# A change to a kernel

A Trainium2 kernel in raw Bass. Each change is traced through the code before it is run; then its result is given, and at the end why.

## The inputs

From the reference program:

~~~python
D_MODEL = 1024
BATCH = 1
SEQ = 1024
DEPTH = 1
DEC_BATCH = 8
DEC_SEQ = 4
PAST_LEN = 8192
PAGE_SIZE = 128
DN_HEADS = 4
DN_DK = 128
DN_DV = 128
DN_CONV = 4
DN_CHUNK = 64
GLA_HEADS = 4
GLA_DK = 64
GLA_DV = 128
GLA_GATE_RANK = 16
GLA_TAU = 16.0
GLA_CHUNK = 64
CONF_DIM = 512
CONF_WIDTH = 31
N_EXPERTS = 64
TOP_K = 8
N_GROUPS = 8
TOPK_GROUPS = 4
EXPERT_FF = 256
SHARED_FF = 256
ROUTE_SCALE = 2.5
MOE_BLOCK = 128
N_BRANCH = 3
BRANCH_DIM = 512
EPS = 1e-6
DN_QK = DN_HEADS * DN_DK
DN_V = DN_HEADS * DN_DV
DN_CONV_CH = 2 * DN_QK + DN_V
GLA_QK = GLA_HEADS * GLA_DK
GLA_V = GLA_HEADS * GLA_DV
IN_SIZES = (DN_CONV_CH, DN_V, DN_HEADS, DN_HEADS, GLA_QK, GLA_QK, GLA_V, GLA_V, GLA_GATE_RANK, 2 * CONF_DIM, N_BRANCH * D_MODEL)
IN_TOTAL = DN_CONV_CH + DN_V + 2 * DN_HEADS + 2 * GLA_QK + 2 * GLA_V + GLA_GATE_RANK + 2 * CONF_DIM + N_BRANCH * D_MODEL
kernel_name = "hybrid_deltanet_gla_conformer_moe_step"
F32 = jnp.float32
~~~

The reference program's inputs, by name, type and shape:

~~~text
x_prompt: float32 [1, 1024, 1024]
x_sample: float32 [8, 4, 1024]
state_delta: float32 [1, 8, 4, 128, 128]
state_delta_conv: float32 [1, 8, 3, 1536]
state_gla: float32 [1, 8, 4, 64, 128]
state_conv: float32 [1, 8, 30, 512]
c_prompt: float32 [1, 1024]
c_sample: float32 [8, 1024]
ada_w: float32 [1, 1024, 6144]
ada_b: float32 [1, 6144]
norm_mix_w: float32 [1, 1024]
w_in: float32 [1, 1024, 7704]
dn_conv_w: float32 [1, 4, 1536]
dn_A_log: float32 [1, 4]
dn_dt_bias: float32 [1, 4]
dn_norm_w: float32 [1, 128]
gla_gate_w: float32 [1, 16, 256]
gla_gate_b: float32 [1, 256]
gla_norm_w: float32 [1, 128]
conf_dw_w: float32 [1, 31, 512]
conf_dw_b: float32 [1, 512]
conf_ln_w: float32 [1, 512]
conf_ln_b: float32 [1, 512]
w_branch: float32 [1, 3, 512, 1024]
w_out: float32 [1, 1024, 1024]
norm_ffn_w: float32 [1, 1024]
router_w: float32 [1, 1024, 64]
router_bias: float32 [1, 64]
exp_w_gate: float32 [1, 64, 1024, 256]
exp_w_up: float32 [1, 64, 1024, 256]
exp_w_down: float32 [1, 64, 256, 1024]
sh_w_gate: float32 [1, 1024, 256]
sh_w_up: float32 [1, 1024, 256]
sh_w_down: float32 [1, 256, 1024]
final_norm_w: float32 [1024]
~~~

## The kernel

This version passes the check below. Parts that the changes do not touch are left out, as marked.

~~~python
from contextlib import ExitStack
import concourse.bass as bass
from concourse import mybir
F32 = mybir.dt.float32
ACT = mybir.ActivationFunctionType
ALU = mybir.AluOpType
AX = mybir.AxisListType
P = 128
D = 1024
KT = D // P
SEQ = 1024
SB, SL = 8, 4
NS = SB * SL
T = SEQ + NS
NCH = 3
CW = T // NCH
C = 128
NC = SEQ // C
H = 4
LEVELS = 7
DNK, DNC = 3, 12
GDK = 64
CFK, CFC = 30, 4
NSEQ = 1 + SB
E_N, FF = 64, 256
EPS = 1e-6
COL = dict(qkv=0, z=1536, ba=2048, gqk=2056, gv=2568, gr=3080, glr=3592, conf=3608, br=4632)
RB, RG, RT, RE = 0, 32, 64, 96
PRM = {}
# ... lines 30 to 32 left out
    PRM[_name] = _at
    _at += _n
N_PRM = _at
WORK = 17920
class Area:
    def __init__(self, ap):
        self.ap, self.at, self.size = ap, 0, ap.shape[1]
    def take(self, *shape):
        n = 1
        for s in shape:
            n *= s
        piece = self.ap[:, self.at:self.at + n]
        self.at += n
        assert self.at <= self.size, (self.at, self.size)
        if len(shape) == 1:
            return piece
        names = "abcd"[:len(shape)]
        return piece.rearrange(f"p ({' '.join(names)}) -> p {' '.join(names)}", **dict(zip(names, shape)))
class Steps:
    def __init__(self, eng, sem):
        self.eng, self.sem, self.n, self.base = eng, sem, 0, 0
    def loop(self, i, per):
        self.base, self.first, self.per = self.n + i * per, self.n, per
        self.n = 0
    def end(self, count):
        assert self.n == self.per, (self.n, self.per)
        self.n, self.base = self.first + self.per * count, 0
    def done(self, ins):
        ins.then_inc(self.sem, 1)
        self.n += 1
    def wait(self):
        self.eng.wait_ge(self.sem, self.base + self.n)
    def __call__(self, ins):
        self.done(ins)
        self.wait()
def chunks(ap):
    return ap.rearrange("p (c w) -> p c w", c=NCH)
# ... lines 70 to 75 stand in the diff
    return ap[:, SEQ:T].rearrange("p (s l) -> p s l", l=SL)
class Core:
    def __init__(self, nc, ctx, a):
# ... lines 79 to 81 left out
        self.xT = sb("xT", KT, T)
        self.x_keep = nc.dram_tensor("x_keep", (P, KT * T), F32, kind="Internal").ap()
        self.big = sb("big", 12 * T + WORK + KT * T)
        self.oT = self.big[:, 0:12 * T].rearrange("p (a b) -> p a b", b=T)
        self.work = self.big[:, 12 * T:12 * T + WORK]
        self.hT = self.big[:, 12 * T + WORK:].rearrange("p (a b) -> p a b", b=T)
        self.ident = sb("ident", P)
        self.ones = sb("ones", P)
# ... lines 90 to 97 left out
        self.prm = sb("prm", P)
        self.mod = sb("mod", 6 * KT, NSEQ)
        self.ps = ctx.enter_context(nc.psum_tensor("ps", [P, 8, 512], F32))
    def sem(self, name):
        self.sems.append(self.nc.alloc_semaphore(name))
        return self.sems[-1]
    def fresh_semaphores(self):
        self.nc.all_engine_barrier()
        self.nc.clear_and_free_semaphores(self.sems)
        self.nc.all_engine_barrier()
# ... lines 108 to 159 stand in the diff
            g.memset(k.pair[:, :, :], 0.0)
            g.memset(k.causal[:, :], 1.0)
            g.memset(k.causal_s[:, :], 1.0)
# ... lines 163 to 165 left out
            st(g.memset(k.ones[:, :], 1.0))
# ... lines 167 to 181 left out
            cs = k.causal_s[:, :].rearrange("p (b r) -> p b r", r=SL)
# ... lines 183 to 194 left out
            g.affine_select(out=k.inseq[:, :], in_=k.inseq[:, :], compare_op=ALU.is_ge, fill=0.0, base=SL - 1,
                            pattern=[[SL, SB]], channel_multiplier=-1)
            for h in range(H):
                for n, r in enumerate((RG + h, RB + h, RE + h)):
                    g.tensor_copy(k.pick[:, 3 * h + n, :], bcast(k.ident[:, r:r + 1], P))
            for j in range(8):
                ins = g.tensor_copy(k.pick8[0:8, j, :], bcast(k.ident[0:8, j:j + 1], P))
            ins.then_inc(consts_done, 1)
# ... lines 203 to 278 stand in the diff
    sq = w.take(2, T)
    rstd = w.take(T)
    squared, summed, rooted = k.sem(tag + "_squared"), k.sem(tag + "_summed"), k.sem(tag + "_rooted")
    scaled, normed, dstep = k.sem(tag + "_mean"), k.sem(tag + "_normed"), k.sem(tag + "_dve_step")
    with nc.Block() as block:
        @block.sync
        def _(sp):
            first_loads(sp)
        @block.scalar
        def _(act):
            for j in range(KT):
                if j >= 2:
                    act.wait_ge(summed, j - 1)
                act.activation(sq[:, j % 2, :], k.xT[:, j, :], ACT.Square).then_inc(squared, 1)
            act.wait_ge(scaled, 1)
            act.activation(rstd[:, :], rstd[:, :], ACT.Sqrt).then_inc(rooted, 1)
            for j in range(KT):
                act.wait_ge(normed, j + 1)
                act.activation(k.hT[:, j, 0:SEQ], k.hT[:, j, 0:SEQ], ACT.Identity, scale=k.mod[:, (slot + 1) * KT + j, 0:1],
                               bias=k.mod[:, slot * KT + j, 0:1])
        @block.tensor
        def _(pe):
            for j in range(KT):
                pe.wait_ge(squared, j + 1)
                for c in range(NCH):
                    ins = pe.matmul(ps[:, c, 0:CW], k.ones[:, :], sq[:, j % 2, c * CW:(c + 1) * CW],
                                    start=(j == 0), stop=(j == KT - 1))
                ins.then_inc(summed, 1)
        @block.vector
        def _(v):
            st = Steps(v, dstep)
            v.wait_ge(summed, KT)
            v.tensor_scalar(chunks(rstd), ps[:, 0:NCH, 0:CW], 1.0 / D, EPS, ALU.mult, ALU.add).then_inc(scaled, 1)
            v.wait_ge(rooted, 1)
            st(v.reciprocal(rstd[:, :], rstd[:, :]))
            for j in range(KT):
                v.tensor_tensor(k.hT[:, j, :], k.xT[:, j, :], rstd[:, :], ALU.mult).then_inc(normed, 1)
            v.wait_ge(normed, KT)
            scale = k.mod[:, (slot + 1) * KT:(slot + 2) * KT, 1:NSEQ]
            s = k.hT[:, :, SEQ:T].rearrange("p k (s l) -> p k s l", l=SL)
            st(v.tensor_tensor(s, s, bcast(scale.unsqueeze(3), KT, SB, SL), ALU.mult))
            v.tensor_tensor(s, s, bcast(k.mod[:, slot * KT:(slot + 1) * KT, 1:NSEQ].unsqueeze(3), KT, SB, SL), ALU.add)
def delta_project(k):
    nc, a, ps = k.nc, k.a, k.ps
    w = Area(k.work[:, :])
    k.qkv = w.take(DNC, T)
    k.low = w.take(T)
    NT9 = NC + 1
    k.gcol, k.Gcol, k.eG, k.eLast, k.coef, k.kdec, k.inv_k, k.sum_q = (w.take(NT9, H) for _ in range(8))
    k.work_after_qkv = w.at
    acc = w.take(2, T)
    tails = w.take(DNC, DNK * NSEQ)
    wsm, head, same = w.take(KT, 24), w.take(12), w.take(NS)
    ba, xa, ea, beta = w.take(NT9, 2 * H), w.take(NT9, H), w.take(NT9, H), w.take(NT9, H)
    spare = Area(k.oT[:, 4:12, :].rearrange("p a b -> p (a b)"))
    ring = spare.take(2, KT, 256)
    cin = spare.take(2, DNK + T)
# ... lines 336 to 343 stand in the diff
    w_loaded = [k.sem(f"qkv_w_loaded{s}") for s in range(2)]
    filled = [k.sem(f"qkv_filled{u}") for u in range(2)]
    emptied = [k.sem(f"qkv_emptied{u}") for u in range(2)]
    conv_done = [k.sem(f"qkv_conv_done{u}") for u in range(2)]
    silu_done, dstep, astep = k.sem("qkv_silu_done"), k.sem("qkv_dve_step"), k.sem("qkv_act_step")
# ... lines 349 to 355 stand in the diff
    squared, sq_summed, sums_ready, roots_done = (k.sem("dn_" + x) for x in ("squared", "sq_summed", "sums_ready", "roots_done"))
    NBQ, NBK = DNC // 2, 2 * H // 2
    def first_loads(sp):
        for at, c0, n in ((0, COL["ba"], 2 * H), (2 * H, COL["glr"], 16)):
            sp.dma_start(wsm[:, :, at:at + n], win[:, :, c0:c0 + n]).then_inc(small_loaded, 16)
        sp.dma_start(head[0:1, 0:H], a["dn_dt_bias"]).then_inc(small_loaded, 16)
        sp.dma_start(head[0:1, H:2 * H], a["dn_A_log"]).then_inc(small_loaded, 16)
        for s in range(2):
# ... lines 364 to 378 stand in the diff
                         tails_rows[32:32 + SB * DNK, :]).then_inc(stored, 16)
            sp.wait_ge(stored, 32)
            sp.wait_ge(x_kept, 16)
        @block.tensor
        def _(pe):
            pe.wait_ge(st_loaded, 32)
            for t in range(DNC):
                pe.transpose(ps[:, 6, t * SB * DNK:(t + 1) * SB * DNK], prev_in[0:SB * DNK, t * P:(t + 1) * P],
                             k.ident[0:SB * DNK, 0:SB * DNK])
            pe.transpose(ps[:, 7, 0:4 * DNC], taps_in, k.ident[64:64 + 4 * DNC, 64:64 + 4 * DNC]).then_inc(st_turned, 1)
            pe.wait_ge(small_loaded, 64)
            for c in range(NCH):
                for j in range(KT):
# ... lines 392 to 405 stand in the diff
                        for j in range(KT):
# ... lines 407 to 416 stand in the diff
            pe.matmul(ps[:, 6, 320:320 + NC * H], k.ones[:, :], flat[:, 0:NC * H], start=True, stop=True)
# ... lines 418 to 424 stand in the diff
                        n = P if t < NC else NS
                        at = (x // H) * NT9 * H + t * H + x % H
                        ins = pe.matmul(ps[0:n, 7, at:at + 1], sq[:, x % 4, t * C:t * C + n], k.ones[:, 0:1], start=True, stop=True)
                    ins.then_inc(sq_summed, 1)
            pe.wait_ge(conv_done[0], NBQ + 1)
            pe.wait_ge(conv_done[1], NBQ + 1)
            pe.wait_ge(emptied[0], NBQ + 1)
            pe.wait_ge(emptied[1], NBQ + 1)
# ... lines 433 to 438 left out
        def _(act):
            st = Steps(act, astep)
            act.sem_inc(silu_done, 2)
            act.activation(cin[:, 0, 0:DNK], k.ones[:, 0:DNK], ACT.Copy, scale=0.0).then_inc(emptied[0], 1)
            act.wait_ge(small_done, 1)
            act.activation(chunks(k.low[0:24, :]), ps[0:24, 3:6, 0:CW], ACT.Copy).then_inc(small_copied, 1)
            act.activation(cin[:, 1, 0:DNK], k.ones[:, 0:DNK], ACT.Copy, scale=0.0).then_inc(emptied[1], 1)
            act.wait_ge(st_copied, 2)
            act.wait_ge(gate_in, 1)
            st(act.activation(ea[:, :, :], ea[:, :, :], ACT.Exp, scale=-1.0))
            act.activation(head[:, 2 * H:3 * H], head[:, H:2 * H], ACT.Exp)
            act.activation(beta[:, :, :], ba[:, :, 0:H], ACT.Sigmoid).then_inc(gate_exp, 1)
            act.activation(ea[:, :, :], ea[:, :, :], ACT.Ln, bias=1.0).then_inc(gate_ln, 1)
            def evacuate(i):
                for u in range(2):
# ... lines 454 to 469 stand in the diff
                if b == NBK:
                    act.wait_ge(G_copied, 1)
                    act.activation(k.eG[:, :, :], k.Gcol[:, :, :], ACT.Exp)
                    act.activation(k.eLast[:, :, :], k.eLast[:, :, :], ACT.Exp)
                    act.activation(k.kdec[:, :, :], k.kdec[:, :, :], ACT.Exp).then_inc(G_exp, 1)
                for x in range(4 * (b - NBK), 4 * (b - NBK) + 4):
                    if x < 4:
                        act.wait_ge(silu_done, 2 + 2 * NBK)
                    else:
                        act.wait_ge(sq_summed, x - 3)
                    act.activation(sq[:, x % 4, :], k.qkv[:, x, :], ACT.Square).then_inc(squared, 1)
                silu(b)
            act.wait_ge(sums_ready, 1)
            act.activation(k.inv_k[:, :, :], k.coef[:, :, :], ACT.Sqrt).then_inc(roots_done, 1)
            act.wait_ge(tails_turned, 1)
            act.wait_ge(silu_done, 2 * NBQ + 2)
# ... lines 486 to 488 left out
        def _(v):
            st = Steps(v, dstep)
            v.wait_ge(st_turned, 1)
            v.tensor_copy(before[:, :, :, :].rearrange("p t s r -> p (t s r)"), ps[:, 6, 0:DNC * SB * DNK]).then_inc(st_copied, 1)
            v.tensor_copy(taps[:, :], ps[:, 7, 0:4 * DNC]).then_inc(st_copied, 1)
            for u in range(2):
                v.sem_inc(conv_done[u], 1)
            v.tensor_copy(same[0:NS, :].rearrange("p (b l) -> p b l", l=SL), bcast(k.inseq[0:NS, :].unsqueeze(2), SB, SL))
            st(v.memset(ba[:, NC, :], 0.0))
            v.wait_ge(small_turned, 1)
# ... lines 499 to 505 left out
            v.scalar_tensor_tensor(k.gcol[:, :, :], xa[:, :, :], -1.0, bcast(head[:, 2 * H:3 * H].unsqueeze(1), NT9, H),
                                   ALU.mult, ALU.mult).then_inc(g_ready, 1)
            def conv(i):
                for u in range(2):
# ... lines 510 to 521 stand in the diff
                        v.scalar_tensor_tensor(y, x, f, y, ALU.mult, ALU.add)
                        ins = v.scalar_tensor_tensor(ys, xs, f, ys, ALU.mult, ALU.add)
# ... lines 524 to 533 stand in the diff
            v.tensor_copy(k.Gcol[0:NS, NC, :], ps[0:NS, 6, 256 + NC * H:256 + NT9 * H])
            st(v.memset(k.eLast[:, NC, :], 0.0))
            v.tensor_copy(k.eLast[:, 0:NC, :], ps[:, 6, 320:320 + NC * H].rearrange("p (t h) -> p t h", h=H))
            st(v.tensor_copy(k.eLast[0:NS, NC, :], ps[0:NS, 6, 320 + NC * H:320 + NT9 * H]))
# ... lines 538 to 543 stand in the diff
            for x, dst in ((0, k.sum_q), (NT9 * H, k.coef)):
                v.tensor_scalar(dst[:, 0:NC, :], ps[:, 7, x:x + NC * H].rearrange("p (t h) -> p t h", h=H), EPS, None, ALU.add)
                ins = v.tensor_scalar(dst[0:NS, NC, :], ps[0:NS, 7, x + NC * H:x + NT9 * H], EPS, None, ALU.add)
            ins.then_inc(sums_ready, 1)
            v.wait_ge(roots_done, 1)
            st(v.reciprocal(k.coef[:, :, :], k.coef[:, :, :]))
# ... lines 550 to 554 left out
            v.wait_ge(silu_done, 2 * NBQ + 2)
# ... lines 556 to 564 left out
GLA_TILES = 12
def delta_rule(k):
    nc, a, ps = k.nc, k.a, k.ps
    w = Area(k.work[:, k.work_after_qkv:])
    k.gla = k.xT
    lo, hi = Area(k.oT[:, 0:4, :].rearrange("p a b -> p (a b)")), Area(k.oT[:, 8:12, :].rearrange("p a b -> p (a b)"))
    ring = k.fill_ring = w.take(3, KT, P)
# ... lines 572 to 577 left out
    x, qe, eGr, S = hi.take(H, C), hi.take(H, C), hi.take(H, C), hi.take(H, C)
    bias, bias_s = lo.take(C), hi.take(NS)
    win = a["w_in"][0].rearrange("(k p) n -> p k n", p=P)
# ... lines 581 to 603 left out
    def fill_points():
        at = {}
# ... lines 606 to 622 left out
    def load_tile(sp, f):
        c0 = COL["gqk"] + f * P if f < GLA_TILES else COL["z"] + (f - GLA_TILES) * P
        sp.dma_start(ring[:, f % 3], win[:, :, c0:c0 + P]).then_inc(fill_loaded[f % 3], 16)
    with nc.Block() as block:
# ... lines 627 to 652 left out
        def _(pe):
# ... lines 654 to 777 left out
            for m in range(2 * H):
                h, half = divmod(m, 2)
# ... lines 780 to 787 left out
        def _(act):
            drained = [0]
            def drain(by):
                while (drained[0] + 1) * KT <= by:
                    u = drained[0]
                    f, c = divmod(u, NCH)
                    cs = slice(c * CW, (c + 1) * CW)
# ... lines 795 to 930 left out
    nc, a, ps = k.nc, k.a, k.ps
# ... lines 932 to 936 left out
    ring, gw = k.fill_ring, k.gla_gw
    late = Area(k.work[:, k.work_after_ring:])
    sig = late.take(2, CW)
    sq = Area(k.work[:, 0:8 * T]).take(H, T)
# ... lines 941 to 945 left out
    S = [carry_w.take(2, P) for _ in range(2)]
    head_q, head_f = carry_w.take(H, NS), carry_w.take(H, NS)
    prod = [t.take(LEVELS + 1, C) for _ in range(2)]
    src, z = k.qkv[:, 2 * H:3 * H, :], k.oT[:, 0:H, :]
    glu = glu_tiles(k)
    win = a["w_in"][0].rearrange("(k p) n -> p k n", p=P)
# ... lines 952 to 962 left out
    lg_abs, lg_ln, bcum_done, squared, rooted, inverted, oa_done, dstep = (
        k.sem("gr_" + x) for x in ("lg_abs", "lg_ln", "bcum_done", "squared", "rooted", "inverted", "oa_done", "dve_step"))
    filled, by_act, by_dve = k.sem("gr_fill_filled"), k.sem("gr_fill_by_act"), k.sem("gr_fill_by_dve")
# ... lines 966 to 991 left out
    at = first_steps
# ... lines 993 to 1334 left out
def conformer_and_merge(k):
    nc, a, ps = k.nc, k.a, k.ps
# ... lines 1337 to 1341 left out
    cs, before, taps = w.take(SB, CFK + SL), w.take(CFC, SB * CFK), w.take(CFK + 1, CFC)
# ... lines 1343 to 1346 left out
    prev_in, taps_in = staging.take(2, CFC * P), staging.take(P)
    NTAP = (CFK + 1) * CFC
    src, gr = k.gla[:, 4:8, :], k.oT[:, 4:8, :]
    sq, mean, rstd = k.xT[:, 0:4, :], k.xT[:, 4, :], k.xT[:, 5, :]
    last = k.xT[:, 6, 0:2 * CFC * P].rearrange("p (a n) -> p a n", a=2)
    fac = k.merged[:, 7, :]
    win = a["w_in"][0].rearrange("(k p) n -> p k n", p=P)
# ... lines 1354 to 1359 left out
    w_loaded = [k.sem(f"cm_w_loaded{s}") for s in range(2)]
    st_loaded, st_turned, st_copied, x_loaded = (k.sem("cm_" + x) for x in ("state_loaded", "state_turned", "state_copied", "x_loaded"))
    g_filled, v_filled, sig_done, v_drained, item_done = (
        k.sem("cm_" + x) for x in ("gate_filled", "value_filled", "sig_done", "value_drained", "item_done"))
    squared, rooted, inverted, silu_done, ob_done, conv_done, centred, dev_squared, ln_rooted, scaled, y_done, tails_stored = (
        k.sem("cm_" + x) for x in ("squared", "rooted", "inverted", "silu_done", "ob_done", "conv_done", "centred", "dev_squared",
                                   "ln_rooted", "scaled", "y_done", "tails_stored"))
    filled, by_act, by_dve, dstep, stored = (k.sem("cm_" + x) for x in ("side_filled", "side_by_act", "side_by_dve", "dve_step", "stored"))
# ... lines 1368 to 1385 left out
        c0 = COL["br"] + n * D + m * P
        sp.dma_start(ring_g[:, s], win[:, :, c0:c0 + P]).then_inc(w_loaded[s], 16)
        sp.dma_start(ring_v[:, s], wb[n][:, :, m * P:(m + 1) * P]).then_inc(w_loaded[s], 16)
    with nc.Block() as block:
# ... lines 1390 to 1417 left out
        def _(pe):
            def side(q):
                for unit in SIDE.get(q, ()):
                    kind, x, c = unit
                    u = order[unit]
                    cs = slice(c * CW, (c + 1) * CW)
# ... lines 1424 to 1433 left out
                    elif kind == "tail":
                        lo, n = ((SEQ, CFK), (CFK + SEQ, NS))[x]
# ... lines 1436 to 1510 left out
        def _(v):
# ... lines 1512 to 1526 left out
            def convolve(count):
                for _ in range(count):
                    if tap_at[0] == NTAP:
                        return
                    j, tap = divmod(tap_at[0], CFK + 1)
                    tap_at[0] += 1
                    cin = glu[:, j, :]
# ... lines 1534 to 1540 left out
                        v.tensor_scalar(o, x_in, f, k.column("conf_dw_b", j), ALU.mult, ALU.add)
                        ins = v.tensor_scalar(os, xs, f, k.column("conf_dw_b", j), ALU.mult, ALU.add)
# ... lines 1543 to 1550 left out
            def side(q):
                for unit in SIDE.get(q, ()):
# ... lines 1553 to 1556 left out
                    bank = ps[:, bank_of(unit), 0:CW]
# ... lines 1558 to 1572 left out
            for q in range(NI):
# ... lines 1574 to 1590 left out
                if q == 14:
                    v.wait_ge(ln_rooted, 1)
                    st(v.reciprocal(rstd[:, :], rstd[:, :]))
                    for t in range(CFC):
                        v.tensor_tensor(y[:, t, :], y[:, t, :], rstd[:, :], ALU.mult).then_inc(scaled, 1)
# ... lines 1596 to 1608 left out
def project_out(k):
    nc, ps = k.nc, k.ps
    w = Area(k.work[:, KT * T:])
    ring, w_loaded = k.out_ring, k.out_loaded
    k.gate_tmp = w.take(KT, SB, SL)
    filled, drained = k.sem("po_filled"), k.sem("po_drained")
    with nc.Block() as block:
        @block.sync
        def _(sp):
            for b in range(2, 4):
                sp.wait_ge(filled, 2 * (b - 1))
                load_out(k, sp, b)
        @block.tensor
        def _(pe):
            for m in range(KT):
                b, u = divmod(m, 2)
                pe.wait_ge(w_loaded[b % 2], 16 * (b // 2 + 1))
# ... lines 1626 to 1631 left out
                ins.then_inc(filled, 1)
        @block.vector
        def _(v):
            for m in range(KT):
                v.wait_ge(filled, m + 1)
# ... lines 1637 to 1641 left out
NT = 9
NG, TOPG, EG, TOPK = 8, 4, 8, 8
NBLK = (E_N + (T * TOPK) // P + 1) // 2 * 2
assert NBLK * P >= T * TOPK and NBLK >= E_N + (T * TOPK - 1) // P
SLOT = 3 * KT * FF
NW = 4
# ... lines 1648 to 1655 stand in the diff
    k.token_idx = w.take(NBLK).bitcast(mybir.dt.int32)
    k.quarter_idx = w.take(NBLK, 4).bitcast(mybir.dt.int32)
# ... lines 1658 to 1664 left out
def route(k):
    nc, a, ps = k.nc, k.a, k.ps
    w = Area(k.ring[:, SLOT:3 * SLOT])
    gates = w.take(NT, E_N)
    rw, bias, brow = w.take(KT, E_N), w.take(E_N), w.take(E_N)
    s, sb, msk, sel = w.take(NT, E_N), w.take(NT, E_N), w.take(NT, E_N), w.take(NT, E_N)
    top2, grp = w.take(NT * NG, 8), w.take(NT, NG)
    gt, eq, before = w.take(NT, NG, NG), w.take(NT, NG, NG), w.take(NG, NG)
# ... lines 1673 to 1675 left out
    place, slots, slot_gate = w.take(NT, E_N), w.take(NT, TOPK), w.take(NT, TOPK)
# ... lines 1677 to 1702 left out
    def first_loads(sp):
        sp.dma_start(rw[:, :, :], a["router_w"][0].rearrange("(k p) e -> p k e", p=P)).then_inc(q["router_loaded"], 16)
        sp.dma_start(brow[0:1, :], a["router_bias"]).then_inc(q["router_loaded"], 16)
# ... lines 1706 to 1944 left out
    nc, a, ps = k.nc, k.a, k.ps
    w = Area(k.big[:, k.moe_rest:MOE])
    x_rows, xT = w.take(2, D), w.take(2, KT, P)
# ... lines 1948 to 1956 left out
    x_turned, up_done, silu_done, hid_done, hid_turned, hid_copied, down_done, y_by_act, y_by_dve = (
        k.sem("ex_" + x) for x in ("x_turned", "up_done", "silu_done", "hid_done", "hid_turned",
                                   "hid_copied", "down_done", "y_by_act", "y_by_dve"))
# ... lines 1960 to 2166 left out
def finish(k):
    nc, a, ps = k.nc, k.a, k.ps
# ... lines 2169 to 2172 left out
    total, eps = w.take(NT), w.take(1)
    loaded, stored = [k.sem(f"fi_loaded{t}") for t in range(NT)], [k.sem(f"fi_stored{u}") for u in range(3)]
    spread_ready, spread_turned, rows_ready, turned, summed, scaled, rooted, finished, eps_ready, dstep = (
# ... lines 2176 to 2179 left out
    with nc.Block() as block:
# ... lines 2181 to 2194 left out
        def _(g):
# ... lines 2196 to 2199 left out
            c0 = PRM["final_norm_w"]
# ... lines 2201 to 2220 left out
        def _(act):
# ... lines 2222 to 2226 left out
            act.wait_ge(eps_ready, 1)
            for t in range(NT):
                n = tokens_of(t)
                act.wait_ge(summed, t + 1)
                act.activation(squares[0:n, t % 2, :], rows[0:n, t, :], ACT.Square, accum_out=total[0:n, t:t + 1]).then_inc(scaled, 1)
                act.wait_ge(scaled, t + 1)
                act.activation(total[0:n, t:t + 1], total[0:n, t:t + 1], ACT.Sqrt, scale=1.0 / D, bias=eps[0:n, :]).then_inc(rooted, 1)
        @block.vector
        def _(v):
            st = Steps(v, dstep)
            def normalise(t):
                n = tokens_of(t)
                v.wait_ge(rooted, t + 1)
# ... lines 2240 to 2254 left out
                if t:
                    normalise(t - 1)
            normalise(NT - 1)
# ... lines 2258 to 2264 stand in the diff
        gla_rule(k)
        k.fresh_semaphores()
        conformer_and_merge(k)
# ... lines 2268 to 2294 left out
~~~

## The check

Each version is built for the chip and then run in the instruction-level simulator with its race detector on. The run must end, and the outputs must be finite and agree with the reference within bounds. A version can fail by a data race, a semaphore race, a deadlock, NaN or inf, wrong values, a read of memory that it has not written, or a refusal by the build. The simulator fills memory that was never written with NaN and refuses most reads of bytes that still belong to an earlier tile. The race detector takes semaphore waits and drains, with what follows from them, as order. Queue order serves between TensorE's matmuls and transposes, except in the row-tile case below; on another engine it does not order a compute instruction's write after an earlier compute instruction's read, whatever the distance. It also counts as data races, when nothing orders them, two engines on one PSUM bank and 32-partition quadrant, reads included; two matmuls from different row tiles of one tiling mode into one bank and quadrant; and two Pool instructions in which different Q7 cores both read or both write the same 16 partitions, the cores being counted from each operand's start partition. A wait on an engine's compute instruction covers its earlier compute instructions. Most reads of SBUF or PSUM bytes last written under another tensor's name are refused, padding included.

## Change 1, to the kernel above

~~~diff
--- before.py
+++ after.py
@@ -70,6 +70,8 @@
 def wait_before_addressed(eng, sem, value, passed):
     eng.wait_ge(sem, value)
     eng.sem_inc(passed, 1)
+def tokens_of(t):
+    return P if t < 8 else NS
 def bcast(ap, *shape):
     return ap.to_broadcast([ap.shape[0], *shape])
 def samples(ap):
@@ -108,52 +110,55 @@
         self.sems = []
     def column(self, name, n=0):
         return self.prm[:, PRM[name] + n:PRM[name] + n + 1]
-def setup(k):
+def setup(k, first_loads):
     nc, a, ps = k.nc, k.a, k.ps
-    w = Area(k.work[:, :])
+    w = Area(k.work[:, 0:DNC * T])
     xin = w.take(9, D)
+    junk = k.hT[:, 0:2, 0:D]
     prm_in = w.take(P)
-    cin = w.take(D)
-    csl = w.take(D)
-    cT = w.take(KT, NSEQ)
-    AW = 512
-    NR = 3
-    NB = 6 * D // AW
-    ring = k.oT[:, :, :].rearrange("p a b -> p (a b)")[:, 0:NR * KT * AW].rearrange("p (s k n) -> p s k n", s=NR, k=KT)
-    mod_rows = w.take(6 * D)
-    x_loaded, prm_loaded, c_loaded = k.sem("x_loaded"), k.sem("prm_loaded"), k.sem("c_loaded")
-    ada_loaded = [k.sem(f"ada_loaded{s}") for s in range(NR)]
+    cin, csl = w.take(D), w.take(D)
+    rstd, eps = w.take(NC + 1), w.take(1)
+    slots = [k.ada_slots[0], k.ada_slots[1]] + [k.oT[:, 4:12, :].rearrange("p a b -> p (a b)")[:, 4096 + x * AG:4096 + (x + 1) * AG] for x in range(2)]
+    x_loaded = [k.sem(f"x_loaded{t}") for t in range(NC + 1)]
+    prm_loaded, c_loaded = k.sem("prm_loaded"), k.sem("c_loaded")
+    ada_loaded, ada_used = [k.sem(f"ada_loaded{s}") for s in range(4)], k.sem("ada_used")
     consts_done, pool_step = k.sem("consts_done"), k.sem("setup_pool_step")
-    ones_done, silu_done = k.sem("ones_done"), k.sem("silu_c_done")
-    x_turned, x_copied = k.sem("x_turned"), k.sem("x_copied")
-    p_turned, p_copied = k.sem("p_turned"), k.sem("p_copied")
-    x_copied_v = k.sem("x_copied_by_vector")
-    mod_done, mod_copied, mod_turned = k.sem("mod_done"), k.sem("mod_copied"), k.sem("mod_turned")
+    silu_done, c_zeroed, eps_ready = k.sem("silu_c_done"), k.sem("c_zeroed"), k.sem("eps_ready")
+    x_turned, x_copied, x_copied_v = k.sem("x_turned"), k.sem("x_copied"), k.sem("x_copied_by_vector")
+    c_turned, c_copied, p_turned, p_copied = k.sem("c_turned"), k.sem("c_copied"), k.sem("p_turned"), k.sem("p_copied")
+    squared, rooted, inverted, rstd_spread, normed = (k.sem("mix_" + x) for x in ("squared", "rooted", "inverted", "rstd_spread", "normed"))
+    mod_copied, mod_turned, mod_ready = k.sem("mod_copied"), k.sem("mod_turned"), k.sem("mod_ready")
     ident_done, dstep = k.sem("ident_done"), k.sem("setup_dve_step")
-    ada = a["ada_w"][0].rearrange("(k p) n -> p k n", p=P)
+    PARTS = ((0, 4 * P, 7, 0), (4 * P, SEQ, 1, 0), (SEQ, T, 0, P))
     with nc.Block() as block:
         @block.sync
         def _(sp):
-            for name, n in (("ada_b", 48), ("norm_mix_w", 8), ("norm_ffn_w", 8), ("conf_dw_b", 4), ("conf_ln_w", 4),
-                            ("conf_ln_b", 4), ("dn_norm_w", 1), ("gla_norm_w", 1), ("gla_gate_b", 2)):
-                src = a[name][0].rearrange("(n p) -> n p", p=P)
-                sp.dma_start(prm_in[PRM[name]:PRM[name] + n, :], src).then_inc(prm_loaded, 16)
-            r = PRM["final_norm_w"]
-            sp.dma_start(prm_in[r:r + 8, :], a["final_norm_w"].rearrange("(n p) -> n p", p=P)).then_inc(prm_loaded, 16)
             sp.dma_start(cin[0:1, :], a["c_prompt"]).then_inc(c_loaded, 16)
             sp.dma_start(cin[1:NSEQ, :], a["c_sample"]).then_inc(c_loaded, 16)
-            for s in range(NR):
-                sp.dma_start(ring[:, s], ada[:, :, s * AW:(s + 1) * AW]).then_inc(ada_loaded[s], 16)
-            sp.dma_start(xin[:, 0:8, :], a["x_prompt"][0].rearrange("(t p) d -> p t d", p=P)).then_inc(x_loaded, 16)
-            sp.dma_start(xin[0:NS, 8, :], a["x_sample"].rearrange("s l d -> (s l) d")).then_inc(x_loaded, 16)
-            with sp.Fori(0, NB // NR - 1) as i:
-                for s in range(NR):
-                    sp.wait_ge(mod_done, i * NR + (s + 1))
-                    sp.dma_start(ring[:, s], ada[:, :, bass.ds((i + 1) * (NR * AW) + s * AW, AW)])\
-                      .then_inc(ada_loaded[s], 16)
+            for t in range(NC):
+                sp.dma_start(xin[:, t, :], a["x_prompt"][0, t * P:(t + 1) * P, :]).then_inc(x_loaded[t], 16)
+                if t == 1:
+                    for name, n in (("ada_b", 48), ("norm_mix_w", 8), ("norm_ffn_w", 8), ("conf_dw_b", 4), ("conf_ln_w", 4),
+                                    ("conf_ln_b", 4), ("dn_norm_w", 1), ("gla_norm_w", 1), ("gla_gate_b", 2)):
+                        src = a[name][0].rearrange("(n p) -> n p", p=P)
+                        sp.dma_start(prm_in[PRM[name]:PRM[name] + n, :], src).then_inc(prm_loaded, 16)
+                    r = PRM["final_norm_w"]
+                    sp.dma_start(prm_in[r:r + 8, :], a["final_norm_w"].rearrange("(n p) -> n p", p=P)).then_inc(prm_loaded, 16)
+            sp.dma_start(xin[0:NS, NC, :], a["x_sample"].rearrange("s l d -> (s l) d")).then_inc(x_loaded[NC], 16)
+            for x in range(KT):
+                if x >= 4:
+                    sp.wait_ge(ada_used, x - 3)
+                load_ada(k, sp, slots[x % 4], 0, x).then_inc(ada_loaded[x % 4], 16)
+            sp.wait_ge(x_turned, 2)
+            sp.wait_ge(squared, 2)
+            first_loads(sp)
+            for x in range(2):
+                sp.wait_ge(ada_used, 5 + x)
+                load_ada(k, sp, slots[x], 1, x).then_inc(k.ada_loaded[x], 16)
         @block.gpsimd
         def _(g):
             st = Steps(g, pool_step)
+            g.memset(eps[:, :], EPS).then_inc(eps_ready, 1)
             st(g.memset(k.ident[:, :], 0.0))
             g.affine_select(out=k.ident[:, :], in_=k.ident[:, :], compare_op=ALU.not_equal, fill=1.0,
                             base=0, pattern=[[-1, P]], channel_multiplier=1).then_inc(ident_done, 1)
@@ -203,76 +208,119 @@
         @block.scalar
         def _(act):
             act.wait_ge(c_loaded, 32)
+            act.wait_ge(c_zeroed, 1)
             act.activation(csl[0:NSEQ, :], cin[0:NSEQ, :], ACT.Silu).then_inc(silu_done, 1)
-            for b in range(NB):
-                act.wait_ge(mod_done, b + 1)
-                act.activation(mod_rows[0:NSEQ, b * AW:(b + 1) * AW], ps[0:NSEQ, 4 + b % 2, :], ACT.Copy).then_inc(mod_copied, 1)
-            for t in range(9):
-                n = P if t < 8 else NS
-                act.wait_ge(x_turned, 2 * t + 2)
-                act.activation(k.xT[:, 4:8, t * P:t * P + n], ps[:, 3, :].rearrange("p (k n) -> p k n", k=4)[:, :, 0:n],
+            for t in range(NC + 1):
+                n = tokens_of(t)
+                act.wait_ge(x_loaded[t], 16)
+                if t >= 2:
+                    act.wait_ge(squared, t - 1)
+                act.activation(junk[0:n, t % 2, :], xin[0:n, t, :], ACT.Square, accum_out=rstd[0:n, t:t + 1]).then_inc(squared, 1)
+                act.wait_ge(x_turned, t + 1)
+                act.activation(k.xT[:, 4:8, t * P:t * P + n], ps[:, 3 + 2 * (t % 2), :].rearrange("p (k n) -> p k n", k=4)[:, :, 0:n],
                                ACT.Copy).then_inc(x_copied, 1)
+            act.wait_ge(squared, NC + 1)
+            act.wait_ge(eps_ready, 1)
+            act.activation(rstd[:, :], rstd[:, :], ACT.Sqrt, scale=1.0 / D, bias=eps[:, :]).then_inc(rooted, 1)
+            act.wait_ge(ada_used, KT)
+            act.activation(k.mod_rows[:, :], ps[:, 6, :], ACT.Copy).then_inc(mod_copied, 1)
+            act.wait_ge(normed, 2)
+            act.wait_ge(mod_ready, 1)
+            for j in range(5, KT):
+                act.activation(k.hT[:, j, 0:SEQ], k.hT[:, j, 0:SEQ], ACT.Identity, scale=k.mod[:, KT + j, 0:1], bias=k.mod[:, j, 0:1])
         @block.tensor
         def _(pe):
             pe.wait_ge(ident_done, 1)
-            pe.wait_ge(prm_loaded, 160)
-            pe.transpose(ps[:, 0, 0:N_PRM], prm_in[0:N_PRM, :], k.ident[0:N_PRM, 0:N_PRM]).then_inc(p_turned, 1)
             pe.wait_ge(silu_done, 1)
             for j in range(KT):
-                ins = pe.transpose(ps[:, 1, j * NSEQ:(j + 1) * NSEQ], csl[0:NSEQ, j * P:(j + 1) * P],
-                                   k.ident[0:NSEQ, 0:NSEQ])
-            ins.then_inc(p_turned, 1)
-            pe.wait_ge(p_copied, 2)
-            def mod_block(b, slot, times):
-                pe.wait_ge(ada_loaded[slot], times * 16)
-                if not (isinstance(b, int) and b < 2):
-                    pe.wait_ge(mod_copied, b - 1)
+                ins = pe.transpose(ps[:, 1, j * 32:(j + 1) * 32], csl[0:32, j * P:(j + 1) * P], k.ident[0:32, 0:32])
+            ins.then_inc(c_turned, 1)
+            for t in range(NC + 1):
+                n = tokens_of(t)
+                pe.wait_ge(x_loaded[t], 16)
+                if t >= 2:
+                    pe.wait_ge(x_copied, t - 1)
+                    pe.wait_ge(x_copied_v, t - 1)
                 for j in range(KT):
-                    ins = pe.matmul(ps[0:NSEQ, 4 + b % 2, :], cT[:, j, :], ring[:, slot, j, :], start=(j == 0), stop=(j == KT - 1))
-                ins.then_inc(mod_done, 1)
-            def turn_mod(b):
-                pe.wait_ge(mod_copied, b + 1)
-                for u in range(AW // P):
-                    n = b * (AW // P) + u
-                    ins = pe.transpose(ps[:, 0, n * NSEQ:(n + 1) * NSEQ], mod_rows[0:NSEQ, n * P:(n + 1) * P],
-                                       k.ident[0:NSEQ, 0:NSEQ])
-                return ins
-            for b in range(NB):
-                mod_block(b, b % NR, b // NR + 1)
-                if b:
-                    turn_mod(b - 1)
-            turn_mod(NB - 1).then_inc(mod_turned, 1)
-            pe.wait_ge(x_loaded, 32)
-            for t in range(9):
-                n = P if t < 8 else NS
-                for half in range(2):
-                    if t:
-                        pe.wait_ge(x_copied if half else x_copied_v, t)
-                    for j in range(4):
-                        ins = pe.transpose(ps[:, 2 + half, j * P:j * P + n],
-                                           xin[0:n, t, (4 * half + j) * P:(4 * half + j + 1) * P],
-                                           k.ident[0:n, 0:n])
-                    ins.then_inc(x_turned, 1)
+                    ins = pe.transpose(ps[:, 2 + 2 * (t % 2) + j // 4, (j % 4) * P:(j % 4) * P + n], xin[0:n, t, j * P:(j + 1) * P],
+                                       k.ident[0:n, 0:n])
+                ins.then_inc(x_turned, 1)
+                if t == 3:
+                    pe.wait_ge(prm_loaded, 160)
+                    pe.transpose(ps[:, 0, 0:N_PRM], prm_in[0:N_PRM, :], k.ident[0:N_PRM, 0:N_PRM]).then_inc(p_turned, 1)
+            pe.wait_ge(inverted, 1)
+            pe.wait_ge(c_copied, 1)
+            for lo, hi, bank, at in PARTS:
+                for t in range(lo // P, -(-hi // P)):
+                    n = tokens_of(t)
+                    ins = pe.matmul(ps[:, bank, at + t * P - lo:at + t * P - lo + n], bcast(rstd[0:n, t:t + 1], P), k.ident[0:n, 0:n],
+                                    start=True, stop=True)
+                ins.then_inc(rstd_spread, 1)
+            for x in range(KT):
+                pe.wait_ge(ada_loaded[x % 4], 16 * (x // 4 + 1))
+                ada_product(k, pe, 6, slots[x % 4], x).then_inc(ada_used, 1)
+            pe.wait_ge(mod_copied, 1)
+            pe.wait_ge(x_copied_v, NC + 1)
+            turn_mod(k, pe, 2).then_inc(mod_turned, 1)
         @block.vector
         def _(v):
             st = Steps(v, dstep)
-            v.wait_ge(p_turned, 1)
-            v.tensor_copy(k.prm[:, 0:N_PRM], ps[:, 0, 0:N_PRM]).then_inc(p_copied, 1)
-            v.wait_ge(p_turned, 2)
-            v.tensor_copy(cT[:, :, :].rearrange("p a b -> p (a b)"), ps[:, 1, 0:KT * NSEQ]).then_inc(p_copied, 1)
+            st(v.memset(rstd[:, :], 1.0))
+            v.memset(csl[0:32, :], 0.0).then_inc(c_zeroed, 1)
+            v.wait_ge(c_turned, 1)
+            v.tensor_copy(k.cT[:, :, :].rearrange("p a b -> p (a b)"), ps[:, 1, 0:KT * 32]).then_inc(c_copied, 1)
+            for t in range(NC + 1):
+                n = tokens_of(t)
+                v.wait_ge(x_turned, t + 1)
+                v.tensor_copy(k.xT[:, 0:4, t * P:t * P + n], ps[:, 2 + 2 * (t % 2), :].rearrange("p (k n) -> p k n", k=4)[:, :, 0:n])\
+                 .then_inc(x_copied_v, 1)
+                if t == 3:
+                    v.wait_ge(p_turned, 1)
+                    v.tensor_copy(k.prm[:, 0:N_PRM], ps[:, 0, 0:N_PRM]).then_inc(p_copied, 1)
+            v.wait_ge(rooted, 1)
+            v.reciprocal(rstd[:, :], rstd[:, :]).then_inc(inverted, 1)
+            v.wait_ge(x_copied, NC + 1)
+            v.wait_ge(x_copied_v, NC + 1)
+            for p, (lo, hi, bank, at) in enumerate(PARTS):
+                v.wait_ge(rstd_spread, p + 1)
+                for half in range(2):
+                    js = slice(4 * half, 4 * half + 4)
+                    ins = v.tensor_tensor(k.hT[:, js, lo:hi], k.xT[:, js, lo:hi],
+                                          bcast(ps[:, bank, at:at + hi - lo].unsqueeze(1), 4, hi - lo), ALU.mult)
+                ins.then_inc(normed, 1)
             v.wait_ge(mod_turned, 1)
-            v.wait_ge(p_copied, 2)
-            st(v.tensor_tensor(k.mod[:, :, :], ps[:, 0, 0:48 * NSEQ].rearrange("p (a b) -> p a b", b=NSEQ),
-                               bcast(k.prm[:, 0:48].unsqueeze(2), 48, NSEQ), ALU.add))
-            for slot, name in ((1, "norm_mix_w"), (4, "norm_ffn_w")):
-                m = k.mod[:, slot * KT:(slot + 1) * KT, :]
-                st.done(v.scalar_tensor_tensor(m, m, 1.0, bcast(k.prm[:, PRM[name]:PRM[name] + 8].unsqueeze(2), 8, NSEQ),
-                                       ALU.add, ALU.mult))
-            for t in range(9):
-                n = P if t < 8 else NS
-                v.wait_ge(x_turned, 2 * t + 1)
-                v.tensor_copy(k.xT[:, 0:4, t * P:t * P + n], ps[:, 2, :].rearrange("p (k n) -> p k n", k=4)[:, :, 0:n])\
-                 .then_inc(x_copied_v, 1)
+            v.wait_ge(p_copied, 1)
+            add_mod(k, v, 0, 2, st).then_inc(mod_ready, 1)
+            v.wait_ge(mod_ready, 1)
+            v.wait_ge(normed, 3)
+            for j in range(5):
+                v.tensor_scalar(k.hT[:, j, 0:SEQ], k.hT[:, j, 0:SEQ], k.mod[:, KT + j, 0:1], k.mod[:, j, 0:1], ALU.mult, ALU.add)
+            s = k.hT[:, :, SEQ:T].rearrange("p k (s l) -> p k s l", l=SL)
+            st(v.tensor_tensor(s, s, bcast(k.mod[:, KT:2 * KT, 1:NSEQ].unsqueeze(3), KT, SB, SL), ALU.mult))
+            v.tensor_tensor(s, s, bcast(k.mod[:, 0:KT, 1:NSEQ].unsqueeze(3), KT, SB, SL), ALU.add)
+AG = 2048
+def load_ada(k, sp, slot, g, x):
+    return sp.dma_start(slot, k.a["ada_w"][0, x * P:(x + 1) * P, g * AG:(g + 1) * AG])
+def ada_product(k, pe, bank, slot, x):
+    for j in range(4):
+        ins = pe.matmul(k.ps[32 * j:32 * j + 32, bank, :], k.cT[:, x, :], slot[:, j * 512:(j + 1) * 512],
+                        start=(x == 0), stop=(x == KT - 1))
+    return ins
+def turn_mod(k, pe, bank):
+    for u in range(4):
+        ins = pe.transpose(k.ps[:, bank, u * P:(u + 1) * P], k.mod_rows[:, u * P:(u + 1) * P], k.ident[:, :])
+    return ins
+def add_mod(k, v, g, bank, st):
+    m = k.mod[:, 16 * g:16 * g + 16, :]
+    ins = v.tensor_tensor(m.rearrange("p (j u) s -> p j u s", u=4),
+                          k.ps[:, bank, :].rearrange("p (u j s) -> p j u s", u=4, j=4)[:, :, :, 0:NSEQ],
+                          bcast(k.prm[:, 16 * g:16 * g + 16].rearrange("p (j u) -> p j u", u=4).unsqueeze(3), 4, 4, NSEQ), ALU.add)
+    if g == 1:
+        return ins
+    st(ins)
+    scale = k.mod[:, (1 if g == 0 else 4) * KT:(2 if g == 0 else 5) * KT, :]
+    c0 = PRM["norm_mix_w" if g == 0 else "norm_ffn_w"]
+    return v.scalar_tensor_tensor(scale, scale, 1.0, bcast(k.prm[:, c0:c0 + KT].unsqueeze(2), KT, NSEQ), ALU.add, ALU.mult)
 def norm(k, tag, slot, first_loads):
     nc, ps = k.nc, k.ps
     w = Area(k.work[:, :])
@@ -336,8 +384,15 @@
     cs = spare.take(2, SB, DNK + SL)
     taps = spare.take((DNK + 1) * DNC)
     before = spare.take(DNC, SB, DNK)
-    prev_in = spare.take(D + 512)
+    prev_in = k.work[:, 0:DNC * P]
     sq = k.oT[:, 0:4, :]
+    k.ada_slots = [sq.rearrange("p a b -> p (a b)")[:, x * AG:(x + 1) * AG] for x in range(2)]
+    keep = Area(k.work[:, WORK - KT * 32 - 512:])
+    k.cT, k.mod_rows = keep.take(KT, 32), keep.take(512)
+    assert w.at <= WORK - KT * 32 - 512
+    k.ada_loaded = [k.sem(f"dn_ada_loaded{s}") for s in range(2)]
+    ada_used, mod_copied, mod_turned, mod_added = (k.sem("dn_" + x) for x in ("ada_used", "mod_copied", "mod_turned", "mod_added"))
+    mod_at = {1: 1, 3: 2}
     taps_in = prev_in[64:64 + 4 * DNC, 0:P]
     tails_rows = acc[:, :, :].rearrange("p a b -> p (a b)")[:, 0:DNC * P]
     win = a["w_in"][0].rearrange("(k p) n -> p k n", p=P)
@@ -349,7 +404,6 @@
     st_loaded, st_turned, st_copied = k.sem("dn_state_loaded"), k.sem("dn_state_turned"), k.sem("dn_state_copied")
     tails_turned, tails_copied = k.sem("dn_tails_turned"), k.sem("dn_tails_copied")
     stored, x_kept = k.sem("dn_conv_state_stored"), k.sem("dn_x_kept")
-    act_passed = k.sem("qkv_act_passed")
     small_loaded, small_done, small_copied, small_turned = (k.sem("dn_small_" + x) for x in ("loaded", "done", "copied", "turned"))
     gate_in, gate_exp, gate_ln, g_ready, g_summed, G_copied, G_exp = (
         k.sem("dn_" + x) for x in ("gate_in", "gate_exp", "gate_ln", "g_ready", "g_summed", "G_copied", "G_exp"))
@@ -364,15 +418,22 @@
             sp.dma_start(ring[:, s], win[:, :, s * 256:(s + 1) * 256]).then_inc(w_loaded[s], 16)
         sp.dma_start(prev_in[0:SB * DNK, :], a["state_delta_conv"][0].rearrange("b r c -> (b r) c")).then_inc(st_loaded, 16)
         sp.dma_start(taps_in, a["dn_conv_w"][0].rearrange("w (t p) -> (w t) p", p=P)).then_inc(st_loaded, 16)
-    norm(k, "mix", 0, first_loads)
+    setup(k, first_loads)
     with nc.Block() as block:
         @block.sync
         def _(sp):
-            sp.dma_start(k.x_keep, k.xT[:, :, :].rearrange("p a b -> p (a b)")).then_inc(x_kept, 16)
-            with sp.Fori(0, NBQ // 2 - 1) as i:
-                for s in range(2):
-                    sp.wait_ge(filled[1], i * 2 + (s + 1))
-                    sp.dma_start(ring[:, s], win[:, :, bass.ds(i * 512 + (2 + s) * 256, 256)]).then_inc(w_loaded[s], 16)
+            for b in range(2, NBQ):
+                if b == 3:
+                    sp.dma_start(k.x_keep, k.xT[:, :, :].rearrange("p a b -> p (a b)")).then_inc(x_kept, 16)
+                for x in range(4 * b - 6, min(4 * b - 2, 2 * KT)):
+                    if x == 4 * b - 4:
+                        sp.wait_ge(filled[1], b - 1)
+                        sp.dma_start(ring[:, b % 2], win[:, :, b * 256:(b + 1) * 256]).then_inc(w_loaded[b % 2], 16)
+                    sp.wait_ge(ada_used, x - 1)
+                    load_ada(k, sp, k.ada_slots[x % 2], 1 + x // KT, x % KT).then_inc(k.ada_loaded[x % 2], 16)
+                if 4 * b - 4 >= 2 * KT:
+                    sp.wait_ge(filled[1], b - 1)
+                    sp.dma_start(ring[:, b % 2], win[:, :, b * 256:(b + 1) * 256]).then_inc(w_loaded[b % 2], 16)
             sp.wait_ge(tails_copied, 2)
             sp.dma_start(a["prompt_state_delta_conv"][0, 0], tails_rows[0:DNK, :]).then_inc(stored, 16)
             sp.dma_start(a["sample_state_delta_conv"][0].rearrange("b r c -> (b r) c"),
@@ -392,14 +453,16 @@
                     ins = pe.matmul(ps[0:24, 3 + c, 0:CW], wsm[:, j, :], k.hT[:, j, c * CW:(c + 1) * CW],
                                     start=(j == 0), stop=(j == KT - 1))
             ins.then_inc(small_done, 1)
-            pe.wait_ge(st_copied, 2)
-            pe.wait_ge(small_copied, 1)
-            for t in range(NT9):
-                n = P if t < NC else NS
-                pe.transpose(ps[0:n, 6, t * 2 * H:(t + 1) * 2 * H], k.low[0:2 * H, t * C:t * C + n], k.ident[0:2 * H, 0:2 * H])
-            pe.matmul(ps[:, 6, 128:128 + 2 * H], k.ones[0:1, :], head[0:1, 0:2 * H], start=True, stop=True).then_inc(small_turned, 1)
-            def block_of(i, s, b):
-                pe.wait_ge(w_loaded[s], (i + 1) * 16)
+            def turn_small():
+                pe.wait_ge(st_copied, 2)
+                pe.wait_ge(small_copied, 1)
+                for t in range(NT9):
+                    n = P if t < NC else NS
+                    pe.transpose(ps[0:n, 6, t * 2 * H:(t + 1) * 2 * H], k.low[0:2 * H, t * C:t * C + n], k.ident[0:2 * H, 0:2 * H])
+                pe.matmul(ps[:, 6, 128:128 + 2 * H], k.ones[0:1, :], head[0:1, 0:2 * H], start=True, stop=True).then_inc(small_turned, 1)
+            def block_of(b):
+                s = b % 2
+                pe.wait_ge(w_loaded[s], (b // 2 + 1) * 16)
                 for u in range(2):
                     pe.wait_ge(emptied[u], b + 1)
                     for c in range(NCH):
@@ -407,10 +470,25 @@
                             ins = pe.matmul(ps[:, 3 * u + c, 0:CW], ring[:, s, j, u * P:(u + 1) * P],
                                             k.hT[:, j, c * CW:(c + 1) * CW], start=(j == 0), stop=(j == KT - 1))
                     ins.then_inc(filled[u], 1)
-            with pe.Fori(0, NBK // 2) as i:
-                for s in range(2):
-                    block_of(i, s, i * 2 + s)
+                    if b == 0 and u == 0:
+                        turn_small()
+                    if b == 2 and u == 0:
+                        pe.wait_ge(mod_copied, 1)
+                        turn_mod(k, pe, 6).then_inc(mod_turned, 1)
+                    if b == NBK + 1 and u == 0:
+                        pe.wait_ge(mod_copied, 2)
+                        pe.wait_ge(G_copied, 1)
+                        turn_mod(k, pe, 6).then_inc(mod_turned, 1)
+                    for x in range(4 * b + 2 * u, 4 * b + 2 * u + 2):
+                        if x < 2 * KT:
+                            pe.wait_ge(k.ada_loaded[x % 2], 16 * (x // 2 + 1))
+                            if x == KT:
+                                pe.wait_ge(mod_copied, 1)
+                            ada_product(k, pe, 7, k.ada_slots[x % 2], x % KT).then_inc(ada_used, 1)
+            for b in range(NBK):
+                block_of(b)
             pe.wait_ge(g_ready, 1)
+            pe.wait_ge(mod_added, 1)
             flat = k.gcol[:, :, :].rearrange("p t h -> p (t h)")
             pe.matmul(ps[:, 6, 256:256 + NC * H], k.causal[:, :], flat[:, 0:NC * H], start=True, stop=True)
             pe.matmul(ps[0:NS, 6, 256 + NC * H:256 + NT9 * H], k.causal_s[0:NS, :], flat[0:NS, NC * H:NT9 * H], start=True, stop=True)
@@ -418,7 +496,7 @@
             pe.matmul(ps[0:NS, 6, 320 + NC * H:320 + NT9 * H], same[0:NS, :],
                       flat[0:NS, NC * H:NT9 * H], start=True, stop=True).then_inc(g_summed, 1)
             for b in range(NBK, NBQ):
-                block_of(b // 2, b % 2, b)
+                block_of(b)
                 for x in range(4 * (b - NBK), 4 * (b - NBK) + 4):
                     pe.wait_ge(squared, x + 1)
                     for t in range(NT9):
@@ -454,16 +532,21 @@
                     act.wait_ge(filled[u], i + 1)
                     act.wait_ge(conv_done[u], i + 1)
                     act.activation(chunks(cin[:, u, DNK:DNK + T]), ps[:, 3 * u:3 * u + 3, 0:CW], ACT.Copy)
-                    act.activation(cs[:, u, :, 0:DNK], before[:, bass.ds(i * 2 + u, 1), :, :].rearrange("p a s r -> p (a s) r"), ACT.Copy)
+                    act.activation(cs[:, u, :, 0:DNK], before[:, i * 2 + u, :, :], ACT.Copy)
                     act.activation(cs[:, u, :, DNK:], ps[:, 3 * u + 2, CW - NS:CW].rearrange("p (s l) -> p s l", l=SL),
                                    ACT.Copy).then_inc(emptied[u], 1)
             def silu(i):
                 for u in range(2):
-                    wait_before_addressed(act, conv_done[u], i + 2, act_passed)
-                    act.activation(k.qkv[:, bass.ds(i * 2 + u, 1), :].rearrange("p a t -> p (a t)"), acc[:, u, :], ACT.Silu)\
+                    act.wait_ge(conv_done[u], i + 2)
+                    act.activation(k.qkv[:, i * 2 + u, :], acc[:, u, :], ACT.Silu)\
                        .then_inc(silu_done, 1)
-            with act.Fori(0, NBK) as i:
+            for i in range(NBK):
                 evacuate(i)
+                if i in mod_at:
+                    act.wait_ge(ada_used, KT * mod_at[i])
+                    if mod_at[i] == 2:
+                        act.wait_ge(mod_turned, 1)
+                    act.activation(k.mod_rows[:, :], ps[:, 7, :], ACT.Copy).then_inc(mod_copied, 1)
                 silu(i)
             for b in range(NBK, NBQ):
                 evacuate(b)
@@ -510,12 +593,13 @@
                     v.wait_ge(emptied[u], i + 2)
                     v.wait_ge(silu_done, i * 2 + (u + 1))
                     for tap in range(DNK + 1):
-                        f = taps[:, bass.ds(i * 2 + (tap * DNC + u), 1)]
+                        at = i * 2 + tap * DNC + u
+                        f = taps[:, at:at + 1]
                         x, y = cin[:, u, tap:tap + SEQ], acc[:, u, 0:SEQ]
                         xs, ys = cs[:, u, :, tap:tap + SL], samples(acc[:, u, :])
                         if tap == 0:
-                            v.tensor_copy(tails[:, bass.ds(i * 2 + u, 1), 0:DNK].rearrange("p a r -> p (a r)"), cin[:, u, SEQ:SEQ + DNK])
-                            v.tensor_copy(tails[:, bass.ds(i * 2 + u, 1), DNK:].rearrange("p a (s r) -> p (a s) r", r=DNK), cs[:, u, :, SL:])
+                            v.tensor_copy(tails[:, i * 2 + u, 0:DNK], cin[:, u, SEQ:SEQ + DNK])
+                            v.tensor_copy(tails[:, i * 2 + u, DNK:].rearrange("p (s r) -> p s r", r=DNK), cs[:, u, :, SL:])
                             v.tensor_scalar(y, x, f, None, ALU.mult)
                             st(v.tensor_scalar(ys, xs, f, None, ALU.mult))
                             continue
@@ -524,10 +608,11 @@
                         if tap < DNK:
                             st(ins)
                     ins.then_inc(conv_done[u], 1)
-            with v.Fori(0, NBK) as i:
-                st.loop(i, 2 * DNK)
+            for i in range(NBK):
                 conv(i)
-                st.end(NBK)
+                if i == 1:
+                    v.wait_ge(mod_turned, 1)
+                    add_mod(k, v, 1, 6, st).then_inc(mod_added, 1)
             v.wait_ge(g_summed, 1)
             st(v.memset(k.Gcol[:, NC, :], 0.0))
             v.tensor_copy(k.Gcol[:, 0:NC, :], ps[:, 6, 256:256 + NC * H].rearrange("p (t h) -> p t h", h=H))
@@ -538,6 +623,8 @@
             v.tensor_tensor(k.kdec[:, :, :], k.eLast[:, :, :], k.Gcol[:, :, :], ALU.subtract).then_inc(G_copied, 1)
             for b in range(NBK, NBQ):
                 conv(b)
+            v.wait_ge(mod_turned, 2)
+            add_mod(k, v, 2, 6, st)
             v.wait_ge(sq_summed, 2 * H)
             v.memset(k.sum_q[:, NC, :], 1.0)
             st(v.memset(k.coef[:, NC, :], 1.0))
@@ -1648,8 +1735,6 @@
 MOE = 12 * T + WORK - (NW - 1) * SLOT
 RANGES = ((0, 3 * E_N // 2), (3 * E_N // 2, 7 * E_N // 4), (7 * E_N // 4, NBLK))
 ROWS = T + P
-def tokens_of(t):
-    return P if t < 8 else NS
 def plan_moe(k):
     k.ring = k.big[:, MOE:MOE + NW * SLOT]
     w = Area(k.big[:, 0:MOE])
@@ -2258,7 +2343,6 @@
 def step_program(nc, a):
     with ExitStack() as ctx:
         k = Core(nc, ctx, a)
-        setup(k)
         delta_project(k)
         k.fresh_semaphores()
         delta_rule(k)
~~~

### Trace

**Step 1, the hunks in order.**
- `tokens_of` moves up in the file.
- `setup` takes `first_loads` and absorbs the mix norm. It uses per-tile `x_loaded`, `junk` in `hT`, `rstd`/`eps` in `work`, four ada slots in `oT`, and banks 0 to 7.
- New helpers: `load_ada`, `ada_product`, `turn_mod`, `add_mod`.
- `delta_project`: `prev_in` moves to `work`. New are `ada_slots`, `cT`, `mod_rows` and semaphores; `act_passed` goes.
- SP, PE, ACT and DVE loops are unrolled, with ada groups 1 and 2 woven in (banks 7 and 6).
- `setup(k)` leaves `step_program`.

**Step 2, space in `work` and `oT`.** Setup takes 9216+128+2048+9+1 = 11402 of 12672. `delta_project` takes 12672+1056+288+2112+324+192+12+32+180 = 16868, and `keep` starts at 17920-256-512 = 17152, so the assert holds. `wsm` and `head` lie above 12672, clear of setup's buffers. Slots 2 and 3 are spare elements 4096 to 8192 of 8448. `ring` is 0 to 4096, so its early load misses them; `cin`, `cs`, `taps` and `before` overlap them but are written only in the next block.

**Step 3, does `first_loads` overwrite live setup data?** `prev_in` is `work` 0 to 1536, which is `xin` tiles 0 and 1. SP first passes `sp.wait_ge(x_turned, 2)` and `sp.wait_ge(squared, 2)`, the two readers of those tiles. Nothing is lost there.

**Step 4, the condition vector.** DVE zeroes `csl[0:32]`, ACT waits `c_zeroed` and writes rows 0 to 8, PE waits `silu_done`. All 32 rows are defined, so all of `cT` (256 columns, bank 1) is written, and rows 9 to 31 give zeros. PE waits `c_copied` before reusing bank 1.

**Step 5, x tiles.** Tile t uses banks 2,3 (even) or 4,5 (odd). At t=2 PE waits both copy counts for 1; at t=8 for 7, meaning tile 6 is out. Tile 8 writes 32 columns per block and the copies read `[:, :, 0:n]`. `junk` slot t%2 is rewritten after `squared` reaches t-1. `rstd` is preset to 1.0, finished by `st` before `c_zeroed`, so the square root over all of column 8 reads written bytes. ACT waits `squared` 9 and `eps_ready`; DVE waits `rooted`.

**Step 6, spreading rstd.** The stationary is `rstd[0:n,t]` repeated 128 times and the moving operand the identity, so every partition gets rstd of the column's token. Parts use bank 7, bank 1 and bank 0 columns 128 to 160. Could bank 0 collide with the DVE copy of `prm`? That copy precedes `inverted` on DVE, and PE waits `inverted`. Each `start=True` clears bits, not data, as the PSUM page of the Trainium skill states, so neighbouring columns survive. Writes to `hT` follow `inverted`, hence the last `junk` write.

**Step 7, ada group 0.** `ada_product` writes quadrant j of bank 6 with 32 columns of output partitions and K=128. Its four accumulation groups sit in different quadrants, which that page calls independent. These are column tiles, not row tiles. Loads x=4..7 wait `ada_used` 1..4. The later group-1 loads wait 5 and 6, after products 4 and 5 last read slots 0 and 1. `turn_mod` into bank 2 waits `x_copied_v` 9, the last reader of that bank.

Row 32j+s, column u*128+p holds output block 4j+u. After the turn, column u*128+32j+s matches `"p (u j s) -> p j u s"` and the bias view `(j u)`. Blocks 16g to 16g+15 cover mod slots 0,1 / 2,3 / 4,5; the scale fix hits slots 1 and 4. Values agree.

**Step 8, modulation.** ACT handles j=5..7 after `normed` 2, which covers columns 0 to 1024; DVE handles j=0..4 after `normed` 3. Samples are columns 1024 to 1056, on DVE only, with `st` between multiply and add. No bytes are shared.

**Step 9, SP in the next block.** b=2 runs x=2..5, with the ring load at x=4 behind `filled[1]` 1. b=3 runs 6..9, ring at 8 behind 2. b=4 runs 10..13, ring at 12 behind 3. b=5 runs 14,15, then ring behind 4. Load x waits `ada_used` x-1, meaning product x-2 is done, the previous reader of its slot. PE waits `16 * (x // 2 + 1)` on that slot's own semaphore, one DMA in flight each.

**Step 10, is there a cycle?** PE b=0: fill u=0, `turn_small`, products 0,1; fill u=1, products 2,3. `turn_small` needs `small_copied`, which ACT gives before waiting on `gate_in`. b=1: products 4..7; SP has issued 4,5 after `filled[1]` 1 and 6,7 after `ada_used` 5,6. ACT at i=1 evacuates, then waits `ada_used` 8, reached with no help from `silu(1)`. PE b=2 u=0 waits `mod_copied` 1 only after that point; DVE after `conv(1)` waits `mod_turned` 1, which needs nothing later from DVE. At i=3 ACT waits `ada_used` 16 from PE b=3; loads 14,15 need `filled[1]` 3 and `ada_used` 13,14. The last: PE b=5 waits `G_copied`, issued before `conv(4)`. The chain moves forward throughout.

**Step 11, banks 6 and 7.** Bank 7 held the taps; product 0 follows `st_copied` 2 in `turn_small`. Product 8 restarts the bank after `mod_copied` 1. The sums of squares follow `squared`, which ACT gives after its second copy. Bank 6: may `turn_mod` at b=2 hit DVE still reading the small gates? PE has passed `emptied[0]` 3, behind ACT's `conv_done[0]` 2, behind `conv(0)`, which follows those reads. The G matmuls wait `mod_added`; the second turn waits `G_copied`. `mod_rows` is rewritten after `mod_turned` 1.

The final `add_mod` reads bank 6 after `conv(5)`; the tail transposes (left out) wait `emptied` of both units, which guards banks 0 to 5. Their bank is not printed.

**Step 12, `sq` against `ada_slots`.** Squares begin at b=4 on ACT, after its own wait for `ada_used` 16. All slot reads and loads are over by then.

**Step 13, unrolled indices and removals.** `before[:, i*2+u]`, `taps` at `i*2+tap*DNC+u` and `tails` views have shapes 8×3, 1 and 3/24, matching their partners. `Steps` keeps base 0 and counts on. `x_keep` is still awaited by `x_kept` 16. `ones_done` and `act_passed` have no remaining printed use.

**Step 14, weighing.** No fault was found. The riskiest access is `turn_mod` into bank 6 in the middle of the projection, closed by `emptied[0]` at 3, `pe.wait_ge(mod_added, 1)` and `pe.wait_ge(G_copied, 1)`. What remains is the unprinted bank of the tail transposes. The forecast is that the version will pass.

Verdict before the run: it passes the check (chance of passing: 83 in 100).

### Result

The version passed the check. It also gave the right result on a Trainium2 chip.

## Why change 1 passed

A near version failed with a data race:

~~~text
PsumBankConflict: PSUM bank conflict (core 0): PE WRITE(ps) and the earlier DVE READ(ps) both use PSUM bank 6, partitions 0-31, and nothing orders them: the earlier instruction is DVE instruction #101 and engine PE is only synchronized with DVE instructions through #80.
Prior Instruction I-1313 : DVE TensorTensor wait:S[dn_mod_turned]>=1 out=[dt.float32@mod_set+144:[[432, 128], [1, 144]]] in=[dt.float32@ps_set+3072:[[4096, 128], [32, 4], [128, 4], [1, 9]], dt.float32@prm_set+16:[[128, 128], [1, 16], [0, 9]]] op=AluOpType.add 
[cut]
~~~

From that version to this one:

~~~diff
--- before.py
+++ after.py
@@ -392,5 +392,5 @@
     assert w.at <= WORK - KT * 32 - 512
     k.ada_loaded = [k.sem(f"dn_ada_loaded{s}") for s in range(2)]
-    ada_used, mod_copied, mod_turned = (k.sem("dn_" + x) for x in ("ada_used", "mod_copied", "mod_turned"))
+    ada_used, mod_copied, mod_turned, mod_added = (k.sem("dn_" + x) for x in ("ada_used", "mod_copied", "mod_turned", "mod_added"))
     mod_at = {1: 1, 3: 2}
     taps_in = prev_in[64:64 + 4 * DNC, 0:P]
@@ -489,4 +489,5 @@
                 block_of(b)
             pe.wait_ge(g_ready, 1)
+            pe.wait_ge(mod_added, 1)
             flat = k.gcol[:, :, :].rearrange("p t h -> p (t h)")
             pe.matmul(ps[:, 6, 256:256 + NC * H], k.causal[:, :], flat[:, 0:NC * H], start=True, stop=True)
@@ -610,7 +611,7 @@
             for i in range(NBK):
                 conv(i)
-                if i == 2:
+                if i == 1:
                     v.wait_ge(mod_turned, 1)
-                    add_mod(k, v, 1, 6, st)
+                    add_mod(k, v, 1, 6, st).then_inc(mod_added, 1)
             v.wait_ge(g_summed, 1)
             st(v.memset(k.Gcol[:, NC, :], 0.0))
~~~

The risky place is bank 6 after `add_mod(k, v, 1, 6, st)`. DVE reads 9 of every 32 columns across the bank there, and PE then writes columns of it from 256 on in the G matmuls.

In the passing version the read signals `mod_added`, and PE has `pe.wait_ge(mod_added, 1)` just before those matmuls. Nothing else orders the pair. `g_ready` comes earlier on DVE. The last `block_of(b)` before the matmuls, b=3, waits `emptied[u]` at 4, which rests on `conv_done[u]` at 3, so only on `conv(1)`.

The near version had neither the semaphore nor the wait, and it ran `add_mod` after `conv(2)`. Its message fits: a DVE TensorTensor waits `dn_mod_turned` at 1, writes mod offset 144 (16 × 9, so g = 1) and reads ps offset 3072 (6 × 512, so bank 6). It is DVE #101, while PE is ordered with DVE only through #80. The PE write is not named; likely it is the first G matmul. Moving `add_mod` to `i == 1` alone would not order it, since it still follows `conv(1)` (not run).

The rule is the check's: two engines on one bank and quadrant conflict, reads included. The PSUM page of the Trainium skill calls it a hardware error. The simulator pass does not settle the chip; the reported chip result is separate evidence.

The trace in hindsight. The forecast was right. Step 11 decided it, with "The G matmuls wait `mod_added`".

Step 14 is false where it names "`turn_mod` into bank 6 in the middle of the projection" as closed by `pe.wait_ge(mod_added, 1)`. That wait stands after the b=2 turn on PE and guards the G matmuls. The b=2 turn is closed by `emptied[0]` at 3, and the b=5 turn by `G_copied`. The access that failed in the near version is the G matmuls, not the turn.

The other numbers recount.

Steps 11 and 14 left the bank of the left-out tail transposes open; the result shows no conflict there. Step 11's claim that `conv(0)` follows the small-gate reads rested on left-out lines.

To carry over. When a new reader of a PSUM bank is woven into an unrolled pipeline, follow the next writer's waits back to the last reader instruction they cover. A wait that ends at an earlier stage such as `conv(1)` does not cover a read placed after it.
